# A change to a kernel

A Trainium2 kernel in raw Bass. Each change is traced through the code before it is run; then its result is given, and at the end why.

## The inputs

From the reference program:

~~~python
D_MODEL = 1024
BATCH = 1
SEQ = 256
DEPTH = 2
CHUNK = 64
Q_BLOCK = 128
N_MIXERS = 2
N_RET_LAYERS = (DEPTH + 1) // 2
N_DIFF_LAYERS = DEPTH // 2
MIX_WIDTH = D_MODEL
MEM_LEN = 256
MEM_HEADS = 4
MEM_HEAD_DIM = 64
MEM_WIDTH = MEM_HEADS * MEM_HEAD_DIM
MAIN_WIDTH = MIX_WIDTH - MEM_WIDTH
RET_HEADS = 6
RET_V_DIM = MAIN_WIDTH // RET_HEADS
RET_QK_DIM = RET_V_DIM // 2
DIFF_HEADS = 6
DIFF_HEAD_DIM = MAIN_WIDTH // (2 * DIFF_HEADS)
DIFF_V_DIM = 2 * DIFF_HEAD_DIM
IN_WIDTH = 3 * MAIN_WIDTH + MEM_WIDTH
FFN_DIM = -(-8 * D_MODEL // (3 * 256)) * 256
EPS = 1e-6
DEPTH_2 = 1
HEAD_DIM = 64
SSD_HEADS = 16
SSD_GROUPS = 2
SSD_STATE = 128
SSD_CONV = 4
SSD_CHUNK = 128
SSD_WIDTH = SSD_HEADS * HEAD_DIM
SSD_BC_WIDTH = SSD_GROUPS * SSD_STATE
SSD_XBC_WIDTH = SSD_WIDTH + 2 * SSD_BC_WIDTH
FOX_HEADS = 16
FOX_WIDTH = FOX_HEADS * HEAD_DIM
MIX_WIDTH_2 = SSD_WIDTH + FOX_WIDTH
D_FF = 2816
FFN_CONV = 3
NORM_EPS = 1e-6
Z_END = SSD_WIDTH
XBC_END = Z_END + SSD_XBC_WIDTH
def setup_inputs(seed=0):
    out = dict(first_inputs(seed))
    for name, value in second_inputs(seed + 1).items():
        if name != "x":
            out[name + "_2"] = value
    return out
def setup_inputs(seed=0):
    import zlib
    import numpy as np
    out = dict(_drawn_inputs(seed))
    spreads = {}
    factors = {'mem_norm_w': 8.0,
     'mem_q_norm_w': 8.0,
     'mem_k_norm_w': 8.0,
     'ret_gn_w': 3.983,
     'diff_q_norm_w': 5.045,
     'diff_k_norm_w': 5.384,
     'diff_lambda_q2': 8.0,
     'diff_subln_w': 5.259,
     'norm_mix_w_2': 4.131,
     'ssd_conv_b_2': 14.709,
     'ssd_norm_w_2': 24.561,
     'fox_q_norm_w_2': 22.566,
     'fox_k_norm_w_2': 8.0,
     'norm_ffn_w_2': 5.796,
     'ffn_conv_b_2': 6.099,
     'ssd_d_2': 64.0}
    for name, (base, spread) in spreads.items():
        noise = np.random.default_rng([zlib.crc32(name.encode()), seed]).standard_normal(out[name].shape)
        drawn = base * np.exp(spread * noise) if base else spread * noise
        out[name] = jnp.asarray(drawn.astype(out[name].dtype))
    for name, factor in factors.items():
        out[name] = (out[name] * factor).astype(out[name].dtype)
    return out
~~~

## The kernel

This version passes the check below. Parts that the changes do not touch are left out, as marked.

~~~python
import math
from contextlib import ExitStack
import numpy as np
import concourse.bass as bass
from concourse import mybir
P = 128
T = 256
DM = 1024
KT = DM // P
FF = 2816
FT = FF // P
RING = 4
AHEAD = 3
EPS = 1e-6
MASKED = 1e30
LAMBDA_INIT = 0.8 - 0.6 * math.exp(-0.3)
# ... lines 17 to 40 left out
CCOL, _at = {}, 0
for _n, _w in CONSTS:
    CCOL[_n] = _at
    _at += _w
NCONST = _at
def constants():
    c = np.zeros((P, NCONST), np.float32)
    def put(name, a):
        c[:, CCOL[name]:CCOL[name] + a.shape[1]] = a
# ... lines 50 to 57 left out
    put("causal", causal)
    put("means64", np.tile(np.kron(np.eye(2), np.full((64, 1), 1 / 64)), 16))
    put("means128", np.full((P, 32), 1 / 128))
    spread = np.zeros((32, P))
    for half in range(2):
        spread[half, 64 * half:64 * half + 64] = -1
        spread[2 + half, 64 * half:64 * half + 64] = 1
# ... lines 65 to 71 stand in the diff
        self.name, self.n, self.blocks, self.ring0, self.out0 = name, n, blocks, ring0, out0
        self.per = len(blocks)
        self.group = 8 // n if name[:2] == "ob" else 1
        self.outs = n // self.per * self.group
        self.banks = 2 if name[:2] in ("in", "oa") else 4
        self.body, self.turns = body, n // body
        self.inputs = OUT_INPUTS.get(name, list(range(sum(blocks))))
    def tile(self, i, c):
        g = self.ring0 + c
        return g % RING, g + self.body * i
# ... lines 82 to 101 left out
        before = self.out0 - 1
        return (before if before % 2 == b else before - 1) + 1
def phases():
    at, out, all_, widths = 0, 0, {}, []
    for name, n, blocks, body in PHASES:
        p = all_[name] = Phase(name, n, blocks, body, at, out)
        at, out = at + n, out + p.outs
        widths += [b * P for b in blocks] * (n // p.per)
    return all_, widths
def plans():
    plan = {0: [[] for _ in range(28)], 1: [[] for _ in range(28)], 2: [[] for _ in range(61)]}
    def at(layer, slot, kind, *key):
        plan[layer][slot].append((kind, *key))
    def norm(layer, slot, tile, soon=False):
        at(layer, slot, "squares", tile)
        at(layer, slot + 1, "norm", tile)
        plan[layer][slot + 2].insert(0, ("spread", tile))
        if soon:
            at(layer, slot + 2, "norm_soon", tile)
        else:
            plan[layer][slot + 3].insert(0, ("norm_out", tile))
    def unit(layer, slot, kind, h, maps=1):
# ... lines 124 to 129 left out
    def mem_pairs(layer):
        for pair in range(2):
# ... lines 132 to 134 left out
            for n in range(2):
                at(layer, slot + 1, "softmax", "mem", 2 * pair + n, 0)
                at(layer, slot + 1 + n, "weights", "mem", 2 * pair + n)
# ... lines 138 to 143 stand in the diff
    norm(0, 2, 18)
    norm(0, 4, 24)
    mem_pairs(0)
    for n, slot in enumerate((5, 6, 9, 10, 13, 14)):
        at(0, slot, "turn", 6 + n)
    for j, slot in enumerate((10, 12, 14)):
        at(0, slot + 1, "ret_out", 2 * j)
        at(0, slot + 2, "ret_out", 2 * j + 1)
        at(0, slot, "ret_scores", 2 * j)
        at(0, slot, "ret_scores", 2 * j + 1)
    for k in (6, 7):
        at(0, 11, "mix", k)
# ... lines 156 to 165 stand in the diff
        norm(1, slot, t)
    norm(1, 16, 6 + 64, True)
    norm(1, 23, 10 + 64, True)
# ... lines 169 to 171 left out
    for n, slot in enumerate((11, 12, 17, 18, 19, 20)):
# ... lines 173 to 175 left out
        first, soft, turned, last = slots
# ... lines 177 to 180 left out
    for h, slot in enumerate((9, 11, 13, 15, 18, 20)):
        for m in range(2):
            at(1, slot, "scores", "diff", h, m)
    for k, slot in ((6, 11), (7, 11), (0, 19), (1, 19), (2, 23), (3, 23), (4, 26), (5, 26)):
# ... lines 185 to 188 left out
    for s, slot in enumerate((13, 14, 14, 15, 15)):
# ... lines 190 to 213 left out
    for g, slot in ((0, 28), (1, 40)):
# ... lines 215 to 219 left out
def program(nc, x_in, mem_in, params_in, consts_in, w, out):
# ... lines 221 to 223 left out
    PH, WIDTH = phases()
    PLAN = plans()
    NRING = len(WIDTH)
    MUL, ADD, SUB = ALU.mult, ALU.add, ALU.subtract
    ds = bass.ds
    with ExitStack() as ctx:
        def sb(name, cols, dt=f32):
            return ctx.enter_context(nc.sbuf_tensor(name, [P, cols], dt))
# ... lines 232 to 236 left out
        act_hi = sb("act_hi", FT * T, f32r)
# ... lines 238 to 241 left out
        u = sb("u", 44 * T)
        v_tok = sb("v_tok", 2 * DM)
        x_tok = sb("x_tok", 2 * DM)
        par = sb("par", NPARAM)
        con = sb("con", NCONST)
        scratch = sb("scratch", 4 * T)
        sq = scratch[:, 0:2 * T]
# ... lines 249 to 255 stand in the diff
        rstd = sb("rstd", T)
        halo = con[:, CCOL["dist"]:CCOL["dist"] + 2 * 264]
        negmax, rowsum, rrow = sb("negmax", 4), sb("rowsum", 4), sb("rrow", 4)
        lam = sb("lam", 8)
        tmp = sb("tmp", 3072)
        roots_b = sb("roots_b", 512)
        spread_r = sb("spread_r", 4 * P, f32r)
        root_hi, root_parts = sb("root_hi", P, f32r), sb("root_parts", P, f32r)
        bank = [ctx.enter_context(nc.psum_tensor(f"bank{b}", [P, 512], f32)) for b in range(8)]
# ... lines 265 to 286 left out
        tile_done = sem("tile_done")
# ... lines 288 to 294 left out
        sq_done, ss_done = sem("sq_done"), sem("ss_done")
        xh_done, xl_done = sem("xh_done"), sem("xl_done")
        ms_done, ln_done, root_done = sem("ms_done"), sem("ln_done"), sem("root_done")
# ... lines 298 to 303 left out
        np_sq, np_ms, np_ln, np_rt, np_nt, np_out = (sem(f"norm_{s}") for s in ("sq", "ms", "ln", "rt", "nt", "out"))
# ... lines 305 to 313 left out
        lam_in, lam_ps, lam_e, lam_done = sem("lam_in"), sem("lam_ps"), sem("lam_e"), sem("lam_done")
        small_zero = sem("small_zero")
        dve_small, act_small, pe_small = sem("dve_small"), sem("act_small"), sem("pe_small")
# ... lines 317 to 325 left out
        def tile(buf, k, width=T):
            return buf[:, ds(k * T, width)]
        def two(buf, h):
            return buf[:, h * T:(h + 1) * T]
        def pcol(name, k=0, rows=P):
            return par[0:rows, ds(k + PCOL[name], 1)]
        def cmat(name, width=P):
            return con[:, CCOL[name]:CCOL[name] + width]
        def eps(which, rows=P):
# ... lines 335 to 341 left out
        NORMS = [("mem", "kv", act_hi, act_lo), ("attn0", "in0", xw_hi, xw_lo), ("ffn0", "up0", xw_hi, xw_lo),
# ... lines 343 to 346 left out
        SPEC = {(0, 20): ("means64", 1.0, 0, "memk0", 0), (0, 24): ("means64", 1.0, 0, "memk1", 0),
# ... lines 348 to 363 left out
        SLOPE = [2.0 ** (-8.0 * (h + 1) / DIFF_HEADS) for h in range(DIFF_HEADS)]
# ... lines 365 to 372 left out
        for layer in range(3):
# ... lines 374 to 396 left out
        def arrived(eng, layer, t):
# ... lines 398 to 406 left out
            else:
                order = ORDER[f"in{layer}"]
                last = order.index(t)
                eng.wait_ge(out_ready, PH[f"in{layer}"].out0 + last + 1)
        def mixed_tile(eng, layer, k):
# ... lines 412 to 417 left out
            if layer == 2 and k < 8:
                eng.wait_ge(np_out, number["norm", ("group_norm", 2, k // 4)] + 1)
# ... lines 420 to 423 left out
            elif layer == 2:
                eng.wait_ge(fx_out, k - 8 + 1)
# ... lines 426 to 431 stand in the diff
                unit_head[n_] = number["weights", key_[:3]]
                unit_ends[n_] = key_[1] != "diff" or key_[3] == 1
        @block.sync
        def _(sp):
            def load(ph, i, c, body):
                slot = (ph.ring0 + c) % RING
                g = ph.ring0 + c + body * i
# ... lines 439 to 454 left out
            sp.dma_start(ring_raw[:, 0:half], w["kv"][ds(0, P), 0:half]).then_inc(half_loaded, 16)
            sp.dma_start(ring_raw[:, half:DM], w["kv"][ds(0, P), half:DM]).then_inc(w_loaded[0], 16)
# ... lines 457 to 461 left out
            sp.dma_start(con[:, 0:early], consts_in[:, 0:early]).then_inc(ones_loaded, 16)
# ... lines 463 to 467 left out
            sp.dma_start(con[:, early:NCONST], consts_in[:, early:NCONST]).then_inc(con_loaded, 16)
            load_kv(6)
            load_kv(7)
            for name, n, _, _ in PHASES:
                ph = PH[name]
                body = 12 if ph.per == 3 else 4
# ... lines 474 to 489 left out
        def _(pe):
            mm = nc.tensor.matmul
            def project(ph, i, c, hi, lo, ready):
# ... lines 493 to 517 left out
                last.then_inc(tile_done, 1)
            def project_group(layer):
                ph = PH[f"ob{layer}"]
                ks = DM // P // ph.group
                for c in range(ph.n):
                    slot, g = ph.tile(0, c)
                    pe.wait_ge(lo_done, g + 1)
                    for j in range(ph.group):
# ... lines 526 to 529 left out
                        for k in range(ks):
# ... lines 531 to 536 left out
                            mm(b, w_hi, tile(act_lo, t), start=False, stop=False)
                            last = mm(b, w_lo, tile(act_hi, t), start=False, stop=k == ks - 1)
                        if j < ph.group - 1:
                            last.then_inc(ob_done, 1)
                        else:
                            last.then_inc(tile_done, 1)
            def mean_square(q):
# ... lines 544 to 555 stand in the diff
                if ph.turns > 1:
                    with pe.Fori(1, ph.turns) as i:
                        for c in range(ph.body):
                            project(ph, i, c, hi, lo, ready)
            def stream_ready(q):
                return lambda k: pe.wait_ge(xl_done, KT * q + k + 1)
# ... lines 562 to 566 left out
            def bank4_free():
                if issued["norm"]:
                    pe.wait_ge(np_out, issued["norm"])
# ... lines 570 to 576 left out
            def norm(layer, t):
# ... lines 578 to 585 left out
                if (layer, t) == (2, 20):
                    pe.wait_ge(act_small, 7)
# ... lines 588 to 599 left out
            def group_norm(layer, g):
                pe.wait_ge(gs_sum, 4 * g + 4)
                bank4_free()
                mm(bank[4][:, 0:T], cmat("ones512"), gsum, start=True, stop=True).then_inc(np_ms, 1)
# ... lines 604 to 618 left out
            def ret_scores(layer, h):
# ... lines 620 to 642 left out
            def scores(layer, kind, h, m):
# ... lines 644 to 662 left out
            def fox_scores(layer, p):
                q0, k0 = 20 + p, 28 + p
                pe.wait_ge(dve_small, 9)
                pe.wait_ge(np_out, norm_of(2, k0) + 1)
                pe.wait_ge(np_out, norm_of(2, q0) + 1)
                if p:
                    pe.wait_ge(fx_pt, 2 * p)
# ... lines 670 to 677 stand in the diff
                        mm(bank[2 + n][:, a:a + width], u[r0:r0 + 64, q0 * T + it * P:q0 * T + (it + 1) * P],
                           u[r0:r0 + 64, k0 * T:k0 * T + width], start=False, stop=False)
                for n in range(2):
                    mm(diagonals(bank[2 + n]), ident_r[:, :], both(mask_r), start=False, stop=True).then_inc(fx_s, 1)
            def fox_weights(layer, p):
# ... lines 683 to 698 left out
            def weights(layer, kind, h):
# ... lines 700 to 705 left out
                blocks_ = [0, 2, 1, 3] if kind == "mem" else [0, 1, 2]
# ... lines 707 to 709 left out
            def values(layer, kind, h):
# ... lines 711 to 713 left out
                    return
                f = number["fill", (layer, t)]
# ... lines 716 to 721 stand in the diff
                    values_causal(o, tok(v_tok, h * P, P, 0), tok(v_tok, h * P, P, 1), p, sm_o)
                    return
                pe.wait_ge(tr_out, number["turn", (0, (22 if layer == 0 else 26) + h // 2)] + 1)
                for tt in range(2):
                    for half in range(2):
                        c0 = (0 if layer == 0 else 2 * P) + (h - 1 + half) * 64
                        last = mm(o[64 * half:64 * half + 64, 0:T], tok(x_tok, c0, 64, tt),
# ... lines 729 to 737 left out
            def small_steps(layer, s):
# ... lines 739 to 741 left out
                pe.wait_ge(dve_small, 7)
# ... lines 743 to 748 left out
            def ssd_decay(layer, h):
                pe.wait_ge(dve_small, 9)
                if h == 0:
                    pe.wait_ge(rstd_done, 6)
# ... lines 753 to 760 stand in the diff
                if p == 0:
                    pe.wait_ge(cb_done, 2)
                bank5_free()
                issued["pair"] = p + 1
                for tt, (q, width) in enumerate(((0, T), (P, P))):
                    for n in range(2):
# ... lines 767 to 773 stand in the diff
            def follow(layer, slot0):
                def then(c):
                    for kind, *key in PLAN[layer][slot0 + c]:
                        if kind in DO:
                            DO[kind](layer, *key)
                return then
# ... lines 780 to 790 stand in the diff
                project_group(layer)
                run(f"up{layer}", xw_hi, xw_lo, stream_ready(q + 1), q + 1)
                run(f"down{layer}", act_hi, act_lo, ffn_ready(layer))
        @block.scalar
        def _(act):
            A = nc.scalar.activation
            def ln_and_exp():
                nc.scalar.preload_act_table_set("natural_log_exp_and_others")
            def split_hi(ph, i, c):
                g0 = ph.ring0 + c + AHEAD
                slot, use, g = g0 % RING, g0 // RING + (ph.body // RING) * i, g0 + ph.body * i
                known = type(i) is int
                if known:
                    if g >= NRING:
                        return
                    use = g // RING
                    slot = g % RING
                width = WIDTH[g] if known else DM
                act.wait_ge(w_loaded[slot], 16 * (use + 1))
                if not (known and g < RING):
                    act.wait_ge(tile_done, g - RING + 1)
                A(ring_hi[:, slot * DM:slot * DM + width], ring_raw[:, slot * DM:slot * DM + width],
                  ACT.Copy).then_inc(hi_done, 1)
            def stream_hi(q, m, src):
                name, _, hi, _ = NORMS[q]
                A(tile(hi, m), tile(src, m), ACT.Copy, scale=pcol(name, m)).then_inc(xh_done, 1)
            def stream_square(q, m, src):
                r = KT * q + m
                if r >= 2:
                    act.wait_ge(ss_done, r - 1)
                A(two(sq, r % 2), tile(src, m), ACT.Square).then_inc(sq_done, 1)
            def stream(q, m, src):
                if q == 6 and m == 0:
                    act.wait_ge(mix_lo, so_far["mix"])
                stream_hi(q, m, src)
                stream_square(q, m, src)
            def inverse_root(q):
                act.wait_ge(ms_done, q + 1)
                A(logs, bank[7][:, 0:T], ACT.Ln, bias=eps(0)).then_inc(ln_done, 1)
                act.wait_ge(ln_done, q + 1)
                if q:
                    act.wait_ge(out_ready, PH[NORMS[q][1]].out0)
                A(rstd[:, :], logs, ACT.Exp, scale=-0.5).then_inc(root_done, 1)
            def run(name, after=None, q=None, unrolled=False, end=None):
                ph = PH[name]
# ... lines 836 to 842 stand in the diff
                            after(ph, i, c)
                if peeled < ph.turns:
                    with act.Fori(peeled, ph.turns) as i:
                        for c in range(ph.body):
                            split_hi(ph, i, c)
# ... lines 848 to 866 left out
            def ffn_split(p, h, f):
                act.wait_ge(prod_done, p + 1)
                A(tile(act_hi, f), two(prod, h), ACT.Copy).then_inc(ffn_hi, 1)
            def silu_gate(p, h, src):
                if not (type(p) is int and p < 2):
                    act.wait_ge(prod_done, p - 1)
                A(two(gate_s, h), src, ACT.Silu).then_inc(silu_done, 1)
# ... lines 874 to 883 left out
            def last_tap(n, taps, j, n_conv, b):
# ... lines 885 to 888 left out
                A(two(tap_a, b), halo[:, b * 264 + 4:b * 264 + 260], ACT.Identity,
                  scale=pcol(wname, j * taps + taps - 1), bias=pcol(bname, j)).then_inc(conv_a, 1)
# ... lines 891 to 922 left out
            def norm(layer, t):
                _, scale, e, _, _ = SPEC[layer, t]
# ... lines 925 to 934 left out
            def decays(layer, h):
                act.wait_ge(con_loaded, 16)
                A(u[:, DECAY + h * 384:DECAY + (h + 1) * 384], cmat("distT", 384), ACT.Exp, scale=LG[h]).then_inc(r_dec, 1)
            def slopes(layer, h):
                act.wait_ge(r_pt, RET_HEADS)
                A(u[:, DECAY + h * 384:DECAY + (h + 1) * 384], cmat("dist", 384), ACT.Copy,
                  scale=SLOPE[h]).then_inc(sloped, 1)
            def ret_out(layer, h):
                act.wait_ge(r_o, h + 1)
                A(tile(u, 37 + h), bank[6][:, 0:T], ACT.Copy).then_inc(r_out, 1)
            def gate_silu(layer, n):
                arrived(act, 0, 13 + 2 * n)
                a = (12 + 2 * n) * T
                A(u[:, a:a + 2 * T], u[:, a:a + 2 * T], ACT.Silu).then_inc(r_gate, 1)
                if n == 2:
                    ln_and_exp()
            def scores(layer, kind, h, m):
# ... lines 952 to 957 left out
                for it, (a, width) in enumerate([(0, T), (T, T)] if kind == "mem" else [(0, P), (P, T)]):
                    c = 2 * (n % 2) + it
                    last = A(p[:, a:a + width], src[:, a:a + width], ACT.Exp, bias=negmax[:, c:c + 1],
                             scale=1.0 if kind == "mem" else -1.0, accum_out=rowsum[:, c:c + 1])
                last.then_inc(sm_e, 1)
            def weights(layer, kind, h):
# ... lines 964 to 968 left out
                A(probs_t(hd)[:, 0:width], bank[5][:, 0:width], ACT.Copy).then_inc(sm_pt, 1)
            def mix(layer, k):
                t = mixed_tile(act, layer, k)
                A(tile(act_hi, k), tile(u, t), ACT.Copy).then_inc(mix_hi, 1)
            def c_times_b(layer, _):
                act.wait_ge(cb_ps, 2)
                for g in range(2):
                    A(cb[:, g * 384:(g + 1) * 384], bank[4 + g][:, 0:384], ACT.Copy).then_inc(cb_done, 1)
            def small_steps(layer, s):
                z, neg = small[:, 0:T], small[:, T:2 * T]
                if s == 1:
                    act.wait_ge(dve_small, 2)
                    A(neg, neg, ACT.Exp).then_inc(act_small, 1)
                    act.wait_ge(act_small, 1)
                    A(neg, neg, ACT.Ln, bias=eps(3, 80)).then_inc(act_small, 1)
# ... lines 984 to 991 stand in the diff
                    A(tok_dt, bank[4][:, 32:64], ACT.Copy).then_inc(act_small, 1)
            def ssd_decay(layer, h):
                act.wait_ge(ss_bc, h + 1)
                if h == 0:
                    act.wait_ge(act_small, 7)
# ... lines 997 to 1002 left out
            def fox_scores(layer, p):
# ... lines 1004 to 1010 left out
            def fox_weights(layer, p):
                for n in range(2):
# ... lines 1013 to 1015 left out
                    A(fox_pt(n), bank[2 + n][:, 0:384], ACT.Copy).then_inc(fx_pt, 1)
            def exact_copies():
                act.wait_ge(con_loaded, 16)
                for dst, name, width in ((ident_r, "ident", P), (mask_r, "causal", P), (pick_r, "pick", 32)):
                    A(dst[:, :], cmat(name, width), ACT.Copy).then_inc(exact, 1)
                for d in range(4):
                    A(spread_r[:, d * P:(d + 1) * P], cmat("spread"), ACT.Copy,
                      scale=con[:, CCOL["groups"] + d:CCOL["groups"] + d + 1]).then_inc(exact, 1)
            def silu_z(layer, _):
# ... lines 1025 to 1030 stand in the diff
                    act.wait_ge(gs_sum, t)
                if t == 4:
                    act.wait_ge(np_ms, number["norm", ("group_norm", 2, 0)] + 1)
                A(gsq if t % 4 else gsum, tile(u, 8 + t), ACT.Square).then_inc(gs_sq, 1)
# ... lines 1035 to 1041 stand in the diff
                        before(c)
                    for kind, *key in PLAN[layer][slot0 + c]:
                        if kind in DO:
                            DO[kind](layer, *key)
# ... lines 1046 to 1051 left out
            for half, loaded, done in ((0, half_loaded, first_hi), (1, w_loaded[0], hi_done)):
                act.wait_ge(loaded, 16)
                a = half * DM // 2
                A(ring_hi[:, a:a + DM // 2], ring_raw[:, a:a + DM // 2], ACT.Copy).then_inc(done, 1)
# ... lines 1056 to 1080 stand in the diff
                if layer < 2:
                    run(f"up{layer}", swiglu(layer), q + 1)
                    ln_and_exp()
                    run(f"down{layer}", into_stream(q + 2), unrolled=True)
            run("up2", conv_swiglu, 6, end=lambda: ffn_split(3 * FT - 1, 1, FT - 1))
            run("down2", None, unrolled=True)
        @block.gpsimd
        def _(pool):
# ... lines 1089 to 1094 stand in the diff
                        pool.wait_ge(ms_done, q)
                    G.tensor_copy(sqsum, two(sq, r % 2)).then_inc(ss_done, 1)
                else:
                    pool.wait_ge(ss_done, r)
                    G.tensor_tensor(sqsum, sqsum, two(sq, r % 2), ADD).then_inc(ss_done, 1)
            def lo(p, h, f):
                pool.wait_ge(ffn_hi, p + 1)
                G.tensor_tensor(tile(act_lo, f), two(prod, h), tile(act_hi, f).bitcast(f32), SUB).then_inc(ffn_lo, 1)
# ... lines 1103 to 1106 left out
            def conv_ffn():
                def product(i, h):
# ... lines 1109 to 1113 left out
                    G.tensor_tensor(two(prod, h), conv_out[:, T:2 * T], two(gate_s, h), MUL).then_inc(prod_done, 1)
# ... lines 1115 to 1120 left out
            def mix(layer, k):
                pool.wait_ge(mix_hi, number["mix", (layer, k)] + 1)
                G.tensor_tensor(tile(act_lo, k), tile(u, mixed_tile(None, layer, k)),
                                tile(act_hi, k).bitcast(f32), SUB).then_inc(mix_lo, 1)
            def ssd_square(layer, t):
                pool.wait_ge(gs_sq, t + 1)
                if t % 4 == 0:
                    pool.nop().then_inc(gs_sum, 1)
# ... lines 1129 to 1150 left out
        def _(dve):
            V = nc.vector
            def split_lo(ph, i, c):
                g0 = ph.ring0 + c + AHEAD
                slot, g = g0 % RING, g0 + ph.body * i
                known = type(i) is int
                if known:
                    if g >= NRING:
                        return
                    slot = g % RING
                width = WIDTH[g] if known else DM
                dve.wait_ge(hi_done, g + 1)
                a, b = slot * DM, slot * DM + width
                V.tensor_tensor(ring_lo[:, a:b], ring_raw[:, a:b], ring_hi[:, a:b].bitcast(f32), SUB).then_inc(lo_done, 1)
            def stream_lo(q, m, src):
                name, _, hi, lo = NORMS[q]
                dve.wait_ge(xh_done, KT * q + m + 1)
                V.scalar_tensor_tensor(tile(lo, m), tile(src, m), pcol(name, m), tile(hi, m).bitcast(f32),
                                       MUL, SUB).then_inc(xl_done, 1)
            def refine(q):
                dve.wait_ge(root_done, q + 1)
                v = bank[7][:, 0:T]
                V.scalar_tensor_tensor(v, v, eps(0), rstd[:, :], ADD, MUL).then_inc(newton, 1)
                dve.wait_ge(newton, 2 * q + 1)
                V.tensor_tensor(v, v, rstd[:, :], MUL).then_inc(newton, 1)
                dve.wait_ge(newton, 2 * q + 2)
                V.scalar_tensor_tensor(rstd[:, :], v, -3.0, rstd[:, :], ADD, MUL).then_inc(rstd_done, 1)
                dve.wait_ge(rstd_done, q + 1)
            def run(name, evac, after=None, q=None, unrolled=False, before=None, before_split=None, end=None):
                ph = PH[name]
                peeled = ph.turns if unrolled else 1
                def step(i, c):
# ... lines 1183 to 1189 stand in the diff
                        dve.wait_ge(tile_done, ph.tile(i, c)[1] + 1)
                        evac(ph, i, c, bank[ph.bank(i, c)][:, 0:T])
                    if before_split:
                        before_split(ph, i, c)
                    if name != "kv":
                        split_lo(ph, i, c)
# ... lines 1196 to 1206 left out
            def kv_evac(ph, i, c, ps):
                V.tensor_tensor(tile(u, 20 + ph.out(i, c) - ph.out0), ps, rstd[:, :], MUL).then_inc(out_ready, 1)
# ... lines 1209 to 1216 left out
            def group_into_stream(layer, q):
                ph = PH[f"ob{layer}"]
                for c in range(ph.n):
                    for j in range(ph.group):
                        m = ph.group * c + j
                        if j < ph.group - 1:
                            dve.wait_ge(ob_done, sum(PH[f"ob{l}"].outs - PH[f"ob{l}"].n for l in range(layer))
                                        + (ph.group - 1) * c + j + 1)
                        else:
                            dve.wait_ge(tile_done, ph.tile(0, c)[1] + 1)
# ... lines 1227 to 1304 left out
            def norm(layer, t):
# ... lines 1306 to 1316 left out
            def norm_out(layer, t):
                _, scale, _, name, k = SPEC[layer, t]
# ... lines 1319 to 1328 left out
            def group_out(layer, g):
# ... lines 1330 to 1338 left out
            def ret_scores(layer, h):
# ... lines 1340 to 1345 left out
            def gated(layer, n):
# ... lines 1347 to 1351 left out
            def scores(layer, kind, h, m):
# ... lines 1353 to 1376 left out
            def softmax(layer, kind, h, m):
# ... lines 1378 to 1391 left out
                elif m == 1:
# ... lines 1393 to 1396 left out
                    for it, (a, width) in enumerate([(0, P), (P, T)]):
                        last = V.scalar_tensor_tensor(p[:, a:a + width], first[:, a:a + width],
                                                      rrow[:, c0 + it:c0 + it + 1], p[:, a:a + width], MUL, ADD)
                    last.then_inc(sm_n, 1)
            def values(layer, kind, h):
                t, full = filled(layer, kind, h)
                if full:
                    dve.wait_ge(sm_o, number["weights", (layer, kind, h)] + 1)
# ... lines 1405 to 1410 stand in the diff
                    dve.wait_ge(dve_small, 1)
                    V.scalar_tensor_tensor(neg, z, -1.0, z, MUL, ALU.min).then_inc(dve_small, 1)
                if s == 2:
                    dve.wait_ge(act_small, 3)
                    dve.wait_ge(small_zero, 2)
                    V.scalar_tensor_tensor(dt[0:16], z[0:16], 0.0, neg[0:16], ALU.max, ADD).then_inc(dve_small, 1)
                    V.scalar_tensor_tensor(lg[64:80], z[64:80], 0.0, neg[64:80], ALU.min, SUB).then_inc(dve_small, 1)
                    dve.wait_ge(dve_small, 4)
                    V.tensor_scalar(lg[0:16], dt[0:16], lam[0:16, 5:6], -1.0, MUL, MUL).then_inc(dve_small, 1)
                    V.memset(neg, 1.0).then_inc(dve_small, 1)
                    dve.wait_ge(dve_small, 6)
# ... lines 1422 to 1430 stand in the diff
                    dve.wait_ge(cb_done, 2)
                dve.wait_ge(ss_e, h + 1)
# ... lines 1433 to 1438 left out
            def ssd_skip(layer, t):
                dve.wait_ge(ss_y, t + 1)
                y = tile(u, 8 + t)
                V.scalar_tensor_tensor(y, y, pcol("skip", t), bank[5][:, 0:T], MUL, ADD).then_inc(ss_s, 1)
            def fox_scores(layer, p):
# ... lines 1444 to 1461 left out
            def ssd_gate(layer, t):
                dve.wait_ge(ss_s, t + 1)
# ... lines 1464 to 1470 stand in the diff
            def follow(layer, slot0, kinds):
                def steps(ph, i, c):
                    for kind, *key in PLAN[layer][slot0 + c]:
                        if kind in kinds:
# ... lines 1475 to 1483 stand in the diff
            dve.wait_ge(weights_loaded, 16)
            V.tensor_scalar(residual, residual, -0.5, None, MUL).then_inc(weighted, 1)
            dve.wait_ge(weighted, 1)
            for m in range(2):
                stream_lo(0, m, u)
            for half, hi, done in ((0, first_hi, first_lo), (1, hi_done, lo_done)):
                dve.wait_ge(hi, 1)
                a = half * DM // 2
                V.tensor_tensor(ring_lo[:, a:a + DM // 2], ring_raw[:, a:a + DM // 2],
                                ring_hi[:, a:a + DM // 2].bitcast(f32), SUB).then_inc(done, 1)
            for m in range(2, KT):
                stream_lo(0, m, u)
            for g in range(1, AHEAD):
                split_lo(PH["kv"], 0, g - AHEAD)
            dve.wait_ge(par_loaded, 16)
            for name, width, s_ in carried:
                cols = par[:, PCOL[name]:PCOL[name] + width]
# ... lines 1501 to 1509 stand in the diff
                last = V.tensor_tensor(lam[0:64, s:s + 1], par[0:64, lc + 2 * s:lc + 2 * s + 1],
                                       par[0:64, lc + 2 * s + 1:lc + 2 * s + 2], MUL)
            last.then_inc(lam_in, 1)
            dve.wait_ge(con_loaded, 16)
            for layer in range(3):
                q = LAST_Q[layer]
                if layer == 1:
                    dve.wait_ge(lam_e, 1)
# ... lines 1518 to 1523 stand in the diff
                    if layer == 2:
                        ssd_conv(ph, i, c)
                    follow(layer, 0, MIDDLE)(ph, i, c)
                n_in = PH[f"in{layer}"].n
# ... lines 1528 to 1542 left out
def kernel(**inputs):
# ... lines 1544 to 1547 left out
    w["kv"] = np.concatenate([column_tiles(a["w_mem_kv"][l]) for l in range(2)])
    def interleaved(m, n):
        return column_tiles(m).reshape(2, n, P, -1).transpose(1, 0, 2, 3).reshape(2 * n * P, -1)
    def rows(m, name):
# ... lines 1552 to 1571 left out
    def put(name, v):
        par[0:v.shape[0], PCOL[name]:PCOL[name] + v.shape[1]] = v
# ... lines 1574 to 1600 left out
    put("eps", np.tile(np.array([[EPS, 64 * EPS, EPS / (1 - LAMBDA_INIT) ** 2, 1.0]], np.float32), (P, 1)))
# ... lines 1602 to 1614 left out
~~~

## The check

Each version is built for the chip and then run in the instruction-level simulator with its race detector on. The run must end, and the outputs must be finite and agree with the reference within bounds. A version can fail by a data race, a semaphore race, a deadlock, NaN or inf, wrong values, a read of memory that it has not written, or a refusal by the build. The simulator fills memory that was never written with NaN and refuses most reads of bytes that still belong to an earlier tile.

## Change 1, to the kernel above

~~~diff
--- before.py
+++ after.py
@@ -65,7 +65,7 @@
     put("spread", np.tile(spread, (4, 1)))
     low = np.isin(np.arange(P) % 32, (2, 3))[:, None]
     put("groups", np.concatenate([np.kron(np.eye(4), np.ones((32, 1))), low], 1))
-    put("pick", np.kron(np.eye(2), np.tile(np.eye(32)[:, :16], (2, 1))))
+    put("pick", np.kron(np.diag([1, -1]), np.tile(np.eye(32)[:, :16], (2, 1))))
     return c
 class Phase:
     def __init__(self, name, n, blocks, body, ring0, out0):
@@ -138,6 +138,7 @@
                 at(layer, slot, "scores", "mem", 2 * pair + n, 0)
     for n, t in enumerate((22, 23, 26, 27)):
         at(0, n, "turn", t)
+    at(0, 1, "lam", 0)
     for h in range(RET_HEADS):
         at(0, h, "decays", h)
     norm(0, 0, 20)
@@ -156,10 +157,10 @@
     norm(0, 13, 37)
     norm(0, 15, 39)
     norm(0, 17, 41)
+    for half_, slot, kind in ((0, 18, "gated"), (1, 19, "gated_soon"), (2, 20, "gated")):
+        at(0, 20 if half_ == 2 else 18, "gate_silu", half_)
+        at(0, slot, kind, half_)
     for half_, slot in ((0, 19), (1, 19), (2, 20)):
-        at(0, slot, "gate_silu", half_)
-    for half_, slot in ((0, 19), (1, 19), (2, 20)):
-        at(0, slot, "gated", half_)
         at(0, slot, "mix", 2 * half_)
         at(0, slot, "mix", 2 * half_ + 1)
     for t, slot in ((18, 2), (0, 3), (6, 5), (2, 7), (8, 9), (4, 13), (10, 15), (8 + 64, 20)):
@@ -249,7 +250,7 @@
         sqsum = scratch[:, 2 * T:3 * T]
         logs = scratch[:, 3 * T:4 * T]
         small = scratch[0:80, :]
-        small_r = sb("small_r", T, f32r)
+        small_r = act_hi[:, 20 * T:22 * T]
         ident_r, mask_r, pick_r = sb("ident_r", P, f32r), sb("mask_r", P, f32r), sb("pick_r", 32, f32r)
         gsum, gsq = sqsum, logs
         cb = u[:, 16 * T:19 * T]
@@ -426,6 +427,14 @@
             else:
                 eng.wait_ge(sm_out, number["fill", (layer, t)] + 1)
             return t
+        def split_steps(ph, i, c):
+            if ph.name != "kv":
+                return [(i, c)]
+            s = ph.body * i + c
+            return [divmod(t, ph.body) for t in ([0, 1] if s == 0 else [s + 1]) if t < ph.n]
+        def x_steps(i, c):
+            s = 4 * i + c - 1
+            return (2 * s, 2 * s + 1) if 0 <= s < KT // 2 else ()
         unit_head, unit_ends = {}, {}
         for (name_, key_), n_ in number.items():
             if name_ == "scores":
@@ -544,12 +553,19 @@
                 if q == 0:
                     pe.wait_ge(ones_loaded, 16)
                 pe.wait_ge(ss_done, KT * (q + 1))
+                if q == 0:
+                    mm(bank[7][:, 0:T], cmat("ones1024"), sqsum, start=True, stop=False)
+                    pe.wait_ge(sq_done, KT)
+                    for r in (KT - 2, KT - 1):
+                        last = mm(bank[7][:, 0:T], cmat("ones1024"), two(sq, r % 2), start=False, stop=r == KT - 1)
+                    last.then_inc(ms_done, 1)
+                    return
                 mm(bank[7][:, 0:T], cmat("ones1024"), sqsum, start=True, stop=True).then_inc(ms_done, 1)
             def run(name, hi, lo, ready, q=None, then=None):
                 ph = PH[name]
                 for c in range(ph.body):
                     project(ph, 0, c, hi, lo, ready)
-                    if c == (1 if name == "kv" else 0) and q is not None:
+                    if c == (2 if name == "kv" else 0) and q is not None:
                         mean_square(q)
                     if then:
                         then(c)
@@ -670,8 +686,7 @@
                 blocks_ = [(0, 0, P), (1, P, T)]
                 for n in range(2):
                     pick = pick_r[:, 16 + 2 * p + n:17 + 2 * p + n].to_broadcast([P, P])
-                    for it, a, width in blocks_:
-                        mm(bank[2 + n][:, a:a + width], pick, small_r[:, 0:width], start=it == 0, stop=False)
+                    mm(bank[2 + n][:, 0:T + P], pick, small_r[:, 0:T + P], start=True, stop=False)
                 for it, a, width in blocks_:
                     for n in range(2):
                         r0 = 64 * n
@@ -716,6 +731,8 @@
                 pe.wait_ge(sm_pt, hd + 1)
                 if f:
                     pe.wait_ge(sm_out, f)
+                else:
+                    pe.wait_ge(lam_e, 1)
                 o, p = bank[6], probs_t(hd)
                 if kind == "diff":
                     pe.wait_ge(tr_out, number["turn", (1, 12 + h)] + 1)
@@ -753,8 +770,7 @@
                 else:
                     pe.wait_ge(ss_e, h)
                 pick = pick_r[:, h:h + 1].to_broadcast([P, P])
-                mm(bank[7][:, 0:T], pick, small_r[:, 0:T], start=True, stop=False)
-                mm(bank[7][:, T:T + P], pick, small_r[:, P:T], start=False, stop=False)
+                mm(bank[7][:, 0:T + P], pick, small_r[:, P:2 * T], start=True, stop=False)
                 mm(diagonals(bank[7]), mask_r[:, :], both(ident_r), start=False, stop=True).then_inc(ss_bc, 1)
             def ssd_out(layer, p):
                 pe.wait_ge(ss_p, 2 * p + 2)
@@ -767,7 +783,12 @@
                         last = mm(bank[5][64 * n:64 * n + 64, q:T], tok(x_tok, (2 * p + n) * 64, 64, tt),
                                   ssd_w(n)[:, tt * T:tt * T + width], start=tt == 0, stop=tt == 1)
                 last.then_inc(ss_y, 1)
+            def lam_sums(layer, _):
+                pe.wait_ge(lam_in, 1)
+                mm(bank[6][:, 0:2], con[0:64, CCOL["ones1024"]:CCOL["ones1024"] + P], lam[0:64, 0:2],
+                   start=True, stop=True).then_inc(lam_ps, 1)
             DO = {"norm": norm, "spread": spread, "group_norm": group_norm, "turn": turn, "ret_scores": ret_scores, "ret_out": ret_out,
+                  "lam": lam_sums,
                   "scores": scores, "weights": weights, "values": values, "cb": c_times_b, "small": small_steps,
                   "ssd_decay": ssd_decay, "ssd_out": ssd_out, "fox_scores": fox_scores,
                   "fox_weights": fox_weights, "fox_values": fox_values}
@@ -780,11 +801,6 @@
             run("kv", act_hi, act_lo, stream_ready(0), 0)
             for layer in range(3):
                 q = LAST_Q[layer]
-                if layer == 1:
-                    pe.wait_ge(lam_in, 1)
-                    mm(bank[5][:, 0:2], con[0:64, CCOL["ones1024"]:CCOL["ones1024"] + P], lam[0:64, 0:2],
-                       start=True, stop=True).then_inc(lam_ps, 1)
-                    pe.wait_ge(lam_e, 1)
                 n_in = PH[f"in{layer}"].n
                 run(f"in{layer}", xw_hi, xw_lo, stream_ready(q), q, follow(layer, 0))
                 run(f"oa{layer}", act_hi, act_lo, mixed_ready(layer), None, follow(layer, n_in))
@@ -836,7 +852,8 @@
                 peeled = ph.turns if unrolled else 1
                 for i in range(peeled):
                     for c in range(ph.body):
-                        split_hi(ph, i, c)
+                        for j, d in split_steps(ph, i, c):
+                            split_hi(ph, j, d)
                         if c == 0 and i == 0 and q is not None:
                             inverse_root(q)
                         if after:
@@ -984,8 +1001,10 @@
                     A(lam[0:16, 5:6], pcol("a_log", 0, 16), ACT.Exp).then_inc(act_small, 1)
                 if s == 3:
                     act.wait_ge(dve_small, 7)
-                    A(small_r[0:16, :], z[0:16], ACT.Copy).then_inc(act_small, 1)
-                    A(small_r[64:80, :], z[64:80], ACT.Copy, scale=-1.0).then_inc(act_small, 1)
+                    for rows in (0, 64):
+                        A(small_r[rows:rows + 16, :].rearrange("p (t d c) -> p t d c", t=2, d=2),
+                          z[rows:rows + 16].rearrange("p (t c) -> p t c", t=2).unsqueeze(2).to_broadcast([16, 2, 2, P]),
+                          ACT.Copy).then_inc(act_small, 1)
                 if s == 4:
                     act.wait_ge(pe_small, 1)
                     A(tok_neg, bank[4][:, 0:32], ACT.Copy, scale=-1.0).then_inc(act_small, 1)
@@ -1025,6 +1044,9 @@
                 arrived(act, 2, 7)
                 A(u[:, 0:8 * T], u[:, 0:8 * T], ACT.Silu).then_inc(z_silu, 1)
                 ln_and_exp()
+            def lam_exp(layer, _):
+                act.wait_ge(lam_ps, 1)
+                A(lam[:, 2:4], bank[6][:, 0:2], ACT.Exp, scale=1024.0).then_inc(lam_e, 1)
             def ssd_square(layer, t):
                 act.wait_ge(ss_g, t + 1)
                 if t:
@@ -1035,7 +1057,7 @@
             DO = {"squares": squares, "norm": norm, "group_norm": group_norm, "turn": turn, "decays": decays, "slopes": slopes,
                   "ret_out": ret_out, "gate_silu": gate_silu, "scores": scores, "weights": weights, "mix": mix,
                   "cb": c_times_b, "small": small_steps, "ssd_decay": ssd_decay, "z_silu": silu_z,
-                  "ssd_square": ssd_square, "fox_scores": fox_scores, "fox_weights": fox_weights}
+                  "ssd_square": ssd_square, "fox_scores": fox_scores, "fox_weights": fox_weights, "lam": lam_exp}
             def follow(layer, slot0, before=None):
                 def after(ph, i, c):
                     if before:
@@ -1056,25 +1078,19 @@
             for m in range(2, KT):
                 act.wait_ge(mem_loaded[m // 2], 16)
                 stream_hi(0, m, u)
-                if m >= 6:
-                    stream_square(0, m - 6, u)
             for g in range(1, AHEAD):
                 split_hi(PH["kv"], 0, g - AHEAD)
-                for m in range(3 * g - 1, 3 * g + 2):
+                for m in range(4 * g - 4, 4 * g):
                     stream_square(0, m, u)
             act.wait_ge(par_loaded, 16)
             def kv_after(ph, i, c):
-                if i == 0:
+                for m in x_steps(i, c):
                     act.wait_ge(x_loaded, 16)
-                    for m in (2 * c, 2 * c + 1):
-                        stream(1, m, x)
+                    stream(1, m, x)
             run("kv", kv_after, 0, unrolled=True)
             exact_copies()
             for layer in range(3):
                 q = LAST_Q[layer]
-                if layer == 1:
-                    act.wait_ge(lam_ps, 1)
-                    A(lam[:, 2:4], bank[5][:, 0:2], ACT.Exp, scale=1024.0).then_inc(lam_e, 1)
                 run(f"in{layer}", follow(layer, 0, ssd_conv if layer == 2 else None), q)
                 run(f"oa{layer}", follow(layer, PH[f"in{layer}"].n))
                 group_into_stream(layer, q + 1)
@@ -1089,6 +1105,9 @@
             G = nc.gpsimd
             def squares(q, m):
                 r = KT * q + m
+                if q == 0 and m >= KT - 2:
+                    pool.nop().then_inc(ss_done, 1)
+                    return
                 pool.wait_ge(sq_done, r + 1)
                 if m == 0:
                     if q:
@@ -1183,7 +1202,8 @@
                     if before:
                         before(ph, i, c)
                     if name == "kv":
-                        split_lo(ph, i, c)
+                        for j, d in split_steps(ph, i, c):
+                            split_lo(ph, j, d)
                     if c % ph.per == ph.per - 1:
                         if type(i) is int and i == 0 and c == 0 and q is not None:
                             refine(q)
@@ -1405,6 +1425,10 @@
                     V.tensor_copy(tile(u, t), bank[6][:, 0:T]).then_inc(sm_out, 1)
             def small_steps(layer, s):
                 z, neg, dt, lg = (small[:, k * T:(k + 1) * T] for k in range(4))
+                def doubled(m):
+                    return m.rearrange("p (t c) -> p t c", t=2).unsqueeze(2).to_broadcast([16, 2, 2, P])
+                def blocks4(m):
+                    return m.rearrange("p (t d c) -> p t d c", t=2, d=2)
                 if s == 0:
                     dve.wait_ge(out_ready, PH["in2"].out0 + 13)
                     V.tensor_scalar(z, z, pcol("small_b", 0, 80), None, ADD).then_inc(dve_small, 1)
@@ -1422,9 +1446,10 @@
                     V.tensor_tensor_scan(z, neg, lg, 0.0, MUL, ADD).then_inc(dve_small, 1)
                 if s == 3:
                     dve.wait_ge(act_small, 5)
-                    V.tensor_tensor(small_r[32:48, :], z[0:16], small_r[0:16, :].bitcast(f32), SUB).then_inc(dve_small, 1)
-                    V.scalar_tensor_tensor(small_r[96:112, :], z[64:80], -1.0, small_r[64:80, :].bitcast(f32),
-                                           MUL, SUB).then_inc(dve_small, 1)
+                    V.tensor_tensor(blocks4(small_r[32:48, :]), doubled(z[0:16]), blocks4(small_r[0:16, :].bitcast(f32)),
+                                    SUB).then_inc(dve_small, 1)
+                    V.tensor_tensor(blocks4(small_r[96:112, :]), doubled(z[64:80]), blocks4(small_r[64:80, :].bitcast(f32)),
+                                    SUB).then_inc(dve_small, 1)
             def ssd_weights(layer, h):
                 s = ssd_w(h)
                 if h == 0:
@@ -1464,7 +1489,7 @@
                 dve.wait_ge(z_silu, 1)
                 y = tile(u, 8 + t)
                 V.tensor_tensor(y, y, tile(u, t), MUL).then_inc(ss_g, 1)
-            DO = {"norm": norm, "norm_out": norm_out, "norm_soon": norm_out, "group_out": group_out, "ret_scores": ret_scores, "gated": gated, "scores": scores,
+            DO = {"norm": norm, "norm_out": norm_out, "norm_soon": norm_out, "group_out": group_out, "ret_scores": ret_scores, "gated": gated, "gated_soon": gated, "scores": scores,
                   "softmax": softmax, "values": values, "small": small_steps, "ssd_weights": ssd_weights,
                   "ssd_skip": ssd_skip, "ssd_gate": ssd_gate, "fox_scores": fox_scores, "fox_probs": fox_probs,
                   "fox_values": fox_values}
@@ -1475,9 +1500,8 @@
                             DO[kind](layer, *key)
                 return steps
             EARLY = {"norm_out", "softmax", "ssd_weights", "ssd_skip", "fox_probs"}
-            MIDDLE = {"group_out"}
+            MIDDLE = {"group_out", "gated_soon"}
             LATE = set(DO) - EARLY - MIDDLE
-            V.memset(small_r[:, :].bitcast(f32), 0.0).then_inc(small_zero, 1)
             carried = [("memq0", 2, 64.0), ("memk0", 2, 1.0), ("gn", 6, 1.0), ("diffq", 1, -64.0), ("diffk", 1, 1.0),
                        ("subln", 1, OUT), ("ssdn", 8, 1.0), ("foxq", 1, 64.0), ("foxk", 1, 1.0)]
             residual = par[:, PCOL["attn0"]:PCOL["memq0"]]
@@ -1501,9 +1525,8 @@
                 V.tensor_scalar(cols, cols, -0.5 * s_, None, MUL).then_inc(weighted, 1)
             dve.wait_ge(weighted, len(carried) + 1)
             def kv_after(ph, i, c):
-                if i == 0:
-                    for m in (2 * c, 2 * c + 1):
-                        stream_lo(1, m, x)
+                for m in x_steps(i, c):
+                    stream_lo(1, m, x)
             run("kv", kv_evac, kv_after, 0, unrolled=True)
             lc = PCOL["lam"]
             for s in range(2):
@@ -1518,6 +1541,8 @@
                     V.tensor_scalar(lam[:, 4:5], lam[:, 3:4], lam[:, 2:3], LAMBDA_INIT, SUB, SUB).then_inc(lam_done, 1)
                     dve.wait_ge(lam_done, 1)
                 if layer == 2:
+                    dve.wait_ge(tile_done, PH["in2"].ring0)
+                    V.memset(small_r.bitcast(f32), 0.0).then_inc(small_zero, 1)
                     V.memset(halo, 0.0).then_inc(halo_zero, 1)
                     dve.wait_ge(halo_zero, 1)
                 def middle(ph, i, c):
~~~

### Trace

1. The diff, in order.
 - "pick" becomes `kron(diag([1,-1]), …)`: the lower-right block is negated.
 - "lam" is planned at layer 0, slot 1.
 - gate_silu and gated move to slots 18 to 20, with a `gated_soon` kind.
 - `small_r` becomes `act_hi[:, 20*T:22*T]`, 512 columns instead of 256.
 - New `split_steps` and `x_steps`.
 - `mean_square(0)` issues three matmuls into bank 7, after c == 2.
 - fox_scores and ssd_decay use one wide pick matmul each.
 - `values` waits `lam_e` at f == 0; `lam_sums` and `lam_exp` use bank 6.
 - ACT and DVE write `small_r` through 4-D patterns.
 - ACT's kv squares are regrouped; Pool's squares 6 and 7 of q = 0 become nops on `ss_done`.
 - MIDDLE gains gated_soon; the memset of `small_r` moves to layer 2.

2. Pick and small_r values. The pattern `(t d c)` with t=2, d=2, c=128 lays out t0,t0,t1,t1. Fox reads columns 0:384 = t0,t0,t1; formerly block 0 took t0 and block 1 took t0,t1, so the content agrees. Ssd reads 128:512 = t0,t1,t1; formerly [0:T] then [P:T], the same. Rows 64:80 and 96:112 now hold +z parts, and pick columns 16:32 carry -1, so the sign is restored. Columns 0:16 are unchanged. Each output is 384 fp32, inside one bank.

3. Operands. `V.tensor_tensor(blocks4(small_r[32:48, :]), doubled(z[0:16]), …)` has both SBUF inputs starting at partition 0; the second has both at 64. The two-input quadrant hazard is not met. Four dimensions with the partition are within the 4-D layout.

4. small_r inside act_hi: does the memset hit tiles still in use? Tiles 20 and 21 are the last two of 22 and serve down1. `dve.wait_ge(tile_done, PH["in2"].ring0)` covers every earlier weight tile, and matmuls complete in program order. Layer 2's mixes use tiles 0 to 15. ffn_split in up2 follows `prod_done`, behind later tile_done values. ACT's write waits `dve_small, 7`, incremented after DVE waited `small_zero, 2`. The other small_zero increment is left out, as are any other views of act_hi; the printed accesses are ordered.

5. lam. DVE raises `lam_in` after its kv run, before in0. PE at slot 1 waits it, writes bank 6 and raises `lam_ps`; ACT reads and raises `lam_e`. The first fill waits `lam_e`, later ones wait `sm_out`. DVE's layer-1 wait remains. The turn bodies and the mem slots are left out, so bank 6 at slot 1 cannot be checked fully; printed bank-6 users are values and ret_out (slot 11 on).

6. kv splitting. s=0 gives t=0,1, so g=3,4; s=1 gives g=5; s=6 gives t=7, g=10; s=7 gives none. in0 step 0 then takes 8+3 = 11, so nothing is skipped. g=4 waits tile_done 1, which PE meets with tile 0. ACT's inverse_root at step 0 waits `ms_done`, issued after PE's third tile; g=1,2 were split earlier and g=0 by halves. No cycle. x_steps runs s=0..3 at steps 1 to 4, giving m=0..7, once each.

7. Gate order. Gates 0 and 1 go at slot 18, gate 2 at 20; gated 0, gated_soon 1 and gated 2 follow at 18, 19, 20. The increments keep 0,1,2. norm_out for 37, 39 and 41 falls at 16, 18 and 20, each EARLY, before the gated that needs it. ORDER is left out, but a later arrival would only delay ACT.

8. Three-part mean square. sqsum then holds squares 0 to 5, and buffers 0 and 1 hold squares 6 and 7. PE waits ss_done 8 and sq_done 8, which needs all increments, nops included. Does r=8 overwrite buffer 0 under PE? ACT's `inverse_root(0)` waits ms_done 1 before the first `x_steps` work, so that write is ordered.

9. The nops' effect on ACT's waits. Pool at m=5 does `pool.wait_ge(sq_done, 6)`, `pool.wait_ge(ss_done, 5)`, then an add reading sq buffer 1, with its increment at completion. Next come
`if q == 0 and m >= KT - 2: pool.nop().then_inc(ss_done, 1)`
with no wait before either. ACT's r=7 square does `act.wait_ge(ss_done, r - 1)`, that is 6, then writes buffer 1. Is 6 reached only by the add of m=5? The removed path made m=6 wait ss_done 6 before its own increment. The new one does not.

10. The Trainium skill's PSUM page states that a nop is a sequencer instruction, held only until prior instructions are dispatched, so its increment can fire while they are in flight. With ss_done at 5 and the m=5 add running, the two nops can take it to 7. ACT's wait for 6 then passes, and `A(two(sq, 1), tile(src, 7), ACT.Square)` writes bytes that Pool's add is still reading. r=6 waits only 5, which the m=5 wait had already met, so it is safe; r=7 is not. The older nop in ssd_square differs: it waits `gs_sq, t + 1`, which at t=4 ACT raises only after gs_sum 4.

11. Could another edge order the pair? ACT between r=5 and r=7 issues only r=6, with its wait for 5. It touches no other Pool semaphore there. No printed line closes it.

12. Weighing. Values, layouts, splits and the small_r alias hold on the printed lines. The exposed access is ACT's square 7 over Pool's read of square 5 in sq buffer 1; it arises at the start of the run, before anything else changed. It also makes the count 6 reachable by different increments, but the observable conflict is on memory. If the nop is in fact held behind the add, the version would pass. The forecast is a data race.

Verdict before the run: it fails with a data race (chance of passing: 42 in 100).

### Result

The version failed with a semaphore race.

~~~text
SemaphoreRace: Activation (I-7911) waits for semaphore $122 ss_done >= 6, which can be met by Pool (I-9874) (incremented it to 6) and also by Pool (I-9875) (incremented it to 7), Pool (I-9876) (incremented it to 8): on hardware the wait may pass after either.
~~~

## Trying a fix

Steps 9 and 10 found it: I-9874 is likely the m=5 add, raising `ss_done` to 6; I-9875 and I-9876 are the unguarded nops. Each nop must follow the preceding increment, so `pool.wait_ge(ss_done, r)` belongs before it. The nop in `ssd_square` already waits `gs_sq`.

~~~diff
--- before.py
+++ after.py
@@ -1107,4 +1107,5 @@
                 r = KT * q + m
                 if q == 0 and m >= KT - 2:
+                    pool.wait_ge(ss_done, r)
                     pool.nop().then_inc(ss_done, 1)
                     return
~~~

The nop for m=6 waits 6 and the nop for m=7 waits 7, so each increment follows the ones that ACT's waits for 6 and 7 count. Square 7 then starts only after the add of square 5. PE still sees 8, and the next Pool increment follows `ms_done`, so no cycle arises. The remaining risk is a later fault hidden by this one, in the gate order, bank 6 or the aliased `small_r`. Chance of passing: 77 in 100.

The patched version passed the check.

The patched version passed, which confirms that the two nops without a wait were the fault of the message; it was not run on a chip. The calls of Pool's `squares` stand in left-out lines; the message's counts of 6, 7 and 8 fit the add of m = 5 and the nops of m = 6 and 7 in that order. The patch cures it: each nop now follows the increment before it. The try's "must" is stricter than the rule, since a nop ordered after ACT's wait would be safe too. Of the change it gives up little: squares 6 and 7 still reach PE without a Pool add, and Pool's next printed step on `ss_done`, the copy at m = 0 of q = 1, waits `ms_done` anyway. Removing both nops and lowering the later `ss_done` counts by two would need more edits.

## Why change 1 failed

For a wait for at least a count, an increment that it did not count is safe when it is ordered after the wait, or after the increments that the wait counted. The nops were ordered after neither. Before the change, the `else` branch of `squares` ran `pool.wait_ge(ss_done, r)` before every later add, so each increment followed the one before it.

By the Trainium skill's PSUM page a chip could be harmed too: ACT could overwrite buffer 1 while Pool still reads it, which would spoil the mean square.

The trace in hindsight. Steps 9 and 10 found the true place. Step 12 went wrong in the kind of failure: it said that the change "also makes the count 6 reachable by different increments, but the observable conflict is on memory", and so forecast a data race. It assumed, without a test, that the overlapping bytes would be reported before the ambiguous count. The check lists a semaphore race as a failure of its own, and the overlap arises only if ACT's wait has already been passed by the wrong increment.

Step 7 went too far in saying that a later arrival "would only delay ACT": ACT also splits the weight tiles of later steps, so a wait for an output whose tile ACT has yet to split would be a deadlock. The passing run shows that the order left out has no such case. Step 8, on PE's wait for all eight increments, holds. The patched version passed with the lost wait restored, and the run showed no second fault.

To carry over. When a compute step is replaced by a nop that keeps a semaphore's count, check that its increment is still ordered after the increments that another engine's wait counts, or after that wait itself. If neither holds for a wait that does not count the nop's increment, and each increment is 1 as here, the wait may be met by the wrong increment: forecast a semaphore race, with the overwrite as what may follow from it.
